# A change to a kernel

A Trainium2 kernel in raw Bass. Each change is traced through the code before it is run; then its result is given, and at the end why.

## The inputs

From the reference program:

~~~python
D_MODEL = 1024
BATCH = 1
SEQ = 512
DEPTH = 2
N_A_LAYERS = DEPTH // 2
N_B_LAYERS = DEPTH - N_A_LAYERS
HG_HEADS = 8
HG_DIM = D_MODEL // HG_HEADS
HG_CHUNK = 32
SW_Q_HEADS = 16
SW_KV_HEADS = 4
SW_HEAD_DIM = D_MODEL // SW_Q_HEADS
SW_GROUP = SW_Q_HEADS // SW_KV_HEADS
SW_WINDOW = 128
REL_BUCKETS = 32
REL_MAX_DIST = 128
FFN_DIM = 2816
CONV_WIDTH = 3
ALPHA = (2.0 * DEPTH) ** 0.25
BETA = (8.0 * DEPTH) ** -0.25
LN_EPS = 1e-5
RMS_EPS = 1e-6
DEPTH_2 = 1
HEAD_DIM = 64
MIX_WIDTH = D_MODEL
POOL_WIDTH = MIX_WIDTH // 4
POOL_GROUPS = 4
POOL_GROUP_DIM = POOL_WIDTH // POOL_GROUPS
POOL_WINDOWS = (2, 4, 8, 16)
FOX_WIDTH = MIX_WIDTH // 2
FOX_HEADS = FOX_WIDTH // HEAD_DIM
MEM_HEADS = 4
MEM_WIDTH = MEM_HEADS * HEAD_DIM
N_MEM = 256
Q_BLOCK = 128
EPS = 1e-6
SPLIT_SIZES = (POOL_WIDTH, POOL_WIDTH, FOX_WIDTH, FOX_WIDTH, FOX_WIDTH, FOX_HEADS, FOX_WIDTH, MEM_WIDTH, MEM_WIDTH)
IN_WIDTH = sum(SPLIT_SIZES)
_drawn_inputs = setup_inputs
def setup_inputs(seed=0):
    out = dict(first_inputs(seed))
    for name, value in second_inputs(seed + 1).items():
        if name != "x":
            out[name + "_2"] = value
    return out
def setup_inputs(seed=0):
    import zlib
    import numpy as np
    out = dict(_drawn_inputs(seed))
    spreads = {}
    factors = {'hgrn_lb_logits': 4.292,
     'hgrn_gnorm_w': 8.0,
     'swa_sinks': 8.0,
     'rel_bias': 4.137,
     'ffn_conv_b': 8.0,
     'norm_g_2': 6.59,
     'pool_scale_2': 8.0,
     'fox_q_g_2': 8.0,
     'fox_k_g_2': 8.0,
     'mem_norm_g_2': 8.0,
     'mem_q_g_2': 8.0,
     'mem_k_g_2': 8.0}
    for name, (base, spread) in spreads.items():
        noise = np.random.default_rng([zlib.crc32(name.encode()), seed]).standard_normal(out[name].shape)
        drawn = base * np.exp(spread * noise) if base else spread * noise
        out[name] = __import__('jax').numpy.asarray(drawn.astype(out[name].dtype))
    for name, factor in factors.items():
        out[name] = (out[name] * factor).astype(out[name].dtype)
    return out
~~~

## The kernel

This version passes the check below. Parts that the changes do not touch are left out, as marked.

~~~python
from contextlib import ExitStack
import numpy as np
import concourse.bass as bass
from concourse import mybir
F32 = mybir.dt.float32
F32R = mybir.dt.float32r
U32 = mybir.dt.uint32
ALU = mybir.AluOpType
ACT = mybir.ActivationFunctionType
AX_X = mybir.AxisListType.X
P = 128
D = 1024
KB = D // P
T = 512
TT = T // P
FFN = 2816
FB = FFN // P
DEPTH = 2
HEADS = 8
LEVELS = 7
BLK = 32
SWH = 16
MEM = 256
ALPHA = (2.0 * DEPTH) ** 0.25
LN_EPS = 1e-5
RMS_EPS = 1e-6
NEG = -1e30
# ... lines 28 to 33 stand in the diff
N_F0 = N_HO + 4
N_D0 = N_F0 + FB
N_KV = N_D0 + FB // 2
N_SO = N_KV + 6
N_F1 = N_SO + 4
N_D1 = N_F1 + FB
N_MEM = N_D1 + FB // 2
N_V = N_MEM + 2
N_QM = N_V + 2
N_FG = N_QM + 1
N_QK0 = N_FG + 1
N_GM = N_QK0 + 1
N_OUT = N_GM + 8
N_ALL = N_OUT + 4
# ... lines 48 to 54 left out
    for name, n in table:
        out[name] = (at, at + n)
        at += n
    return out, at
PCOL, NPAR = columns(PARAMS)
CCOL, NCON = columns(CONSTS)
def build(nc, stream, x_t, mem_t, params, consts, masks, sinks, rel_in, w_pool, out):
    bias_rows = nc.dram_tensor("bias_rows", (P, SWH, 2 * P), F32).ap()
    forget_rows = nc.dram_tensor("forget_rows", (8, T), F32).ap()
    bias_toeplitz = bass.AP(bias_rows.tensor, 0, [[SWH * 2 * P - 1, P], [2 * P, SWH], [1, 2 * P]])
    forget_bcast = [bass.AP(forget_rows.tensor, 2 * T * j, [[0, P], [T, 2], [1, T]]) for j in range(4)]
    sinks_bcast = bass.AP(sinks.tensor, 0, [[0, P], [1, SWH]])
    with ExitStack() as ctx:
        def sb(name, shape, dt=F32, scope=ctx):
# ... lines 69 to 74 stand in the diff
        H = sb("H", [P, KB, T])
        AH = sb("AH", [P, KB, T], F32R)
        AL = sb("AL", [P, KB, T], F32R)
        RAW = [sb(f"RAW{s}", [P, 2048]) for s in range(2)]
        WH = [sb(f"WH{s}", [P, 2048], F32R) for s in range(2)]
        WL = [sb(f"WL{s}", [P, 2048], F32R) for s in range(2)]
        PAR = sb("PAR", [P, NPAR])
        CON = sb("CON", [P, NCON])
        with ExitStack() as s:
            SQH, RH = sb("SQH", [P, T], F32, s), sb("RH", [P, T], F32, s)
# ... lines 85 to 94 stand in the diff
            MTB = sb("MTB", [P, 4, MEM], F32, s)
        INV = sb("INV", [P, 2, T])
        SINK3 = SINK[:, :].rearrange("p (o x b) -> p o x b", o=2, x=2)
        par = {k: PAR[:, a:b] for k, (a, b) in PCOL.items()}
        con = {k: CON[:, a:b] for k, (a, b) in CCOL.items()}
# ... lines 100 to 109 stand in the diff
            REL = sb("REL", [BUCKETS, SWH + 2 * P], F32, s)
# ... lines 111 to 118 stand in the diff
                DD = sb("DD", [P, 2, 2, T], F32, s1)
                QT = sb("QT", [P, 2, 2, T], F32, s1)
                KT_ = sb("KT_", [P, 2, 2, T], F32, s1)
                SS = sb("SS", [P, 2, TT, P], F32, s1)
                VV0 = sb("VV0", [P, TT, 2 * P], F32, s1)
                KK, BB, QQ, VV = (KK0, KK1), (BB0, BB1), (QQ0, QQ1), (VV0, VV1)
            with ExitStack() as s1:
                BIAS = sb("BIAS", [P, SWH, 2 * P], F32, s1)
                KT = sb("KT", [P, 2, T], F32, s1)
                VT = sb("VT", [P, TT, 2 * P], F32, s1)
                QB = sb("QB", [P, 8, T], F32, s1)
                PL = sb("PL", [P, 3, 4, 2 * P + 8], F32, s1)
                PT = sb("PT", [P, 2, 8, P], F32, s1)
            with ExitStack() as s1:
                sb("MS_GAP", [P, 40 * 256], F32, s1)
                MS = sb("MS", [P, KB, MEM], F32, s1)
# ... lines 135 to 160 left out
            TO = con["carry"]
        with ExitStack() as s:
            MH, ML = (sb(n, [P, KB, MEM], F32R, s) for n in ("MH", "ML"))
            with ExitStack() as s1:
                TN = sb("TN", [P, KB, T], F32, s1)
        with ExitStack() as s:
            WH4 = sb("WH4", [P, 2048], F32R, s)
            with ExitStack() as s1:
                RAW4 = sb("RAW4", [P, 2048], F32, s1)
            WL4, WH5 = sb("WL4", [P, 2048], F32R, s), sb("WH5", [P, 2048], F32R, s)
            with ExitStack() as s1:
                RAW5 = sb("RAW5", [P, 2048], F32, s1)
            WL5 = sb("WL5", [P, 2048], F32R, s)
        RAW += [RAW2, RAW3, RAW4, RAW5]
# ... lines 175 to 182 stand in the diff
                MR = sb("MR", [P, MEM], F32, s1)
            with ExitStack() as s1:
# ... lines 185 to 197 stand in the diff
        PIECES = ((0,), (1,), (2, 3), (4, 5), (6, 7))
        w_loaded = [sem("w_loaded0"), sem("w_loaded1")]
        e_loaded = [sem("e_loaded0"), sem("e_loaded1")]
        e_hi, e_lo = sem("e_hi"), sem("e_lo")
        w_hi, w_lo, hg_lo, w_used = sem("w_hi"), sem("w_lo"), sem("hg_lo"), sem("w_used")
        consts_in, rel_loaded, mem_loaded = sem("consts_in"), sem("rel_loaded"), sem("mem_loaded")
        x_loaded = [sem(f"x_loaded{q}") for q in range(len(PIECES))]
        first_loaded = [sem(f"first_loaded{q}") for q in range(len(PIECES) - 1)] + [w_loaded[0]]
        first_hi, first_lo, x_high, par_in = sem("first_hi"), sem("first_lo"), sem("x_high"), sem("par_in")
        x_back, inv_loaded = sem("x_back"), sem("inv_loaded")
        a_ready, ah_ready, o_ready, g_ready = sem("a_ready"), sem("ah_ready"), sem("o_ready"), sem("g_ready")
        m_ready, mh_ready = sem("m_ready"), sem("mh_ready")
        rel_mm, rows_made, rows_stored, bias_loaded = (sem(n) for n in ("rel_mm", "rows_made", "rows_stored", "bias_loaded"))
# ... lines 211 to 223 left out
        m_squared, m_added, m_summed, m_rstd, tm_made = (sem(n) for n in ("m_squared", "m_added", "m_summed", "m_rstd", "tm_made"))
# ... lines 225 to 245 left out
        LAST_UNITS = [("mem", b, (2 * h, 2 * h + 1)) for b in range(2) for h in range(2)] + \
# ... lines 247 to 254 left out
        def keys_in(unit):
            return 2 * P if unit[0] == "mem" else (unit[2][0] + 1) * P
        def gate_of(unit):
            return unit[1] if unit[0] == "mem" else (2, 3, 0, 1)[unit[1]]
        def mixed_row(unit):
            return 6 + unit[1] if unit[0] == "mem" else 2 + unit[1]
# ... lines 261 to 288 left out
        def cols_of(half):
            return slice(T // 2 * half, T // 2 * half + T // 2)
        block = ctx.enter_context(nc.Block())
        @block.sync
        def _(sp):
# ... lines 294 to 303 left out
            def load_loop(n0, count):
                skip = extras_before(n0 - 2)
                with sp.Fori(0, count // 2) as i:
# ... lines 307 to 312 left out
            for q, ks in enumerate(PIECES):
                part, ms = slice(256 * ks[0], 256 * ks[-1] + 256), slice(ks[0], ks[-1] + 1)
# ... lines 315 to 329 left out
            load_loop(N_F0 + 4, FB + 2)
# ... lines 331 to 347 left out
            load_loop(N_F1 + 4, FB + 2)
# ... lines 349 to 361 left out
        def _(pool):
            def split_cols(n, raw, w, skip):
                pool.wait_ge(w_hi, hi_done(n, skip))
                for q in range(4):
                    part = slice(512 * q, 512 * q + 512)
                    pool.tensor_tensor(WL[w][:, part], RAW[raw][:, part], WH[w][:, part].bitcast(F32),
                                       ALU.subtract).then_inc(w_lo, 1)
            def split_rows(n, raw, w, skip):
# ... lines 370 to 372 left out
                for q in range(4):
                    part = slice(256 * q, 256 * q + 256)
                    pool.tensor_tensor(wl[:, :, part], raw[:, :, part], wh[:, :, part].bitcast(F32),
                                       ALU.subtract).then_inc(w_lo, 1)
            def span(split, n0, count):
                skip = extras_before(n0)
                with pool.Fori(0, count // 2) as i:
# ... lines 380 to 384 left out
            span(split_cols, N_F0 + 2, FB - 2)
            span(split_rows, N_D0, FB // 2)
            span(split_cols, N_KV + 2, 4)
            span(split_rows, N_SO, 4)
            span(split_cols, N_F1 + 2, FB - 2)
            span(split_rows, N_D1, FB // 2)
# ... lines 391 to 393 left out
        def _(pe):
            def three(out_, wh, wl, xh, xl, start, stop, shared=False):
                pe.matmul(out_, wh, xh, start=start, stop=False, skip_group_check=shared)
                pe.matmul(out_, wh, xl, start=False, stop=False, skip_group_check=shared)
                return pe.matmul(out_, wl, xh, start=False, stop=stop, skip_group_check=shared)
# ... lines 399 to 406 left out
            def col_chunk(n, slot, banks, xh, xl, ms=(0, 1), ready=None, w=T, last=True, mid=None, ks=range(KB), skip=None):
                wh, wl = wcols(slot)
                for k in ks:
# ... lines 410 to 417 left out
                    for m in ms:
                        mm = three(banks[m][:, 0:w], wh[:, k, m * P:m * P + P], wl[:, k, m * P:m * P + P],
                                   xh[:, k], xl[:, k], k == 0, k == KB - 1)
                if last and ks[-1] == KB - 1:
                    mm.then_inc(w_used, 1)
            def tok_chunk(n, slot, outs, c0, c1, xh, xl, last=True, mid=None, ts=None):
                ts = ts or range(len(outs))
                wh, wl = wcols(slot)
                for t in ts:
                    if mid and t == 2:
                        mid()
                    for k in range(KB):
                        if t == 0 and k % 2 == 0:
                            lo_ready(n, k // 2)
                        mm = three(outs[t], xh[:, k, t * P:t * P + P], xl[:, k, t * P:t * P + P],
                                   wh[:, k, c0:c1], wl[:, k, c0:c1], k == 0, k == KB - 1)
                if last and ts[-1] == len(outs) - 1:
                    mm.then_inc(w_used, 1)
            def row_chunk(n, slot, j, xh, xl, first, last, ms=range(8), at=range(8), skip=None):
                wh, wl = wrows(slot)
                for m in ms:
                    if m % 2 == 0:
                        lo_ready(n, m // 2, skip)
                    for k in range(2):
                        xk = bass.ds(2 * j + k, 1)
                        mm = three(bk(at[m]), wh[:, k, m * P:m * P + P], wl[:, k, m * P:m * P + P],
                                   xh[:, xk].squeeze(1), xl[:, xk].squeeze(1), first and k == 0, last and k == 1)
                    if last and m < 7:
# ... lines 446 to 458 stand in the diff
                for n in (last - 1, last):
                    if idx in (0, 2):
                        pe.wait_ge(o_ready, 8 - 2 * (last - n) if idx == 0 else 16)
                    for p in LN_PAIRS[idx]:
                        lo_ready(n, p)
                        block(n, 0, 2 * p, n == last)
                        mm = block(n, 0, 2 * p + 1, n == last)
                        if n == last:
                            mm.then_inc(r_done, 1)
                for i, p in enumerate(LN_PAIRS[idx]):
                    pe.wait_ge(y_ready, 8 * idx + i + 1)
                    block(last - 1, 1, 2 * p, False)
                    block(last, 1, 2 * p, True)
                    if i == 1:
                        first_sums(idx, 0)
                    mm = block(last - 1, 1, 2 * p + 1, False)
                    if i == 3:
                        mm.then_inc(w_used, 1)
                    block(last, 1, 2 * p + 1, True).then_inc(w_used if i == 3 else r_done, 1)
                    if i == 1:
                        first_sums(idx, 1)
# ... lines 480 to 505 left out
            def next_chunks(idx):
                c0 = LN_LAST[idx] + 1
                ks = [2 * p + c for p in LN_PAIRS[idx] for c in range(2)]
                banks = {c0 + c: tuple(bk(2 * pair + m) for m in range(2)) for c, pair in enumerate(LN_NEXT[idx])}
                def part(n, half, places):
                    wh, wl = wcols(slot(n))
                    ts = cols_of(half)
                    for i in places:
# ... lines 514 to 520 left out
                        for m in range(2):
                            mm = three(banks[n][m][:, ts], wh[:, k, m * P:m * P + P], wl[:, k, m * P:m * P + P],
                                       AH[:, k, ts], AL[:, k, ts], i == 0, i == KB - 1)
                    if half == 1 and i == KB - 1:
# ... lines 525 to 537 left out
            def hgrn(it, last):
                kk, bb, qq, vv = KK[it % 2], BB[it % 2], QQ[it % 2], VV[it % 2]
                pair_a, pair_b = bank[2], bank[3]
                def level(lv):
                    out_ = pair_b if lv in (0, 3, 4, 6) else pair_a
# ... lines 543 to 545 left out
                    for h in range(2):
                        for c in range(TT):
                            cs = slice(c * P, c * P + P)
                            if lv < 2:
                                for b in range(0, P, 2 * m):
                                    early, late = (slice(c * P + b + x, c * P + b + x + m) for x in (0, m))
# ... lines 552 to 557 left out
                def turn_kd():
                    pe.wait_ge(kd_made, it + 1)
                    pe.wait_ge(level_picked, 8 * it + 1)
                    for h in range(2):
                        for c in range(TT - 1):
                            mm = pe.transpose(pair_b[:, h, c * P:c * P + P], KD[:, h, c * P:c * P + P], con["ident"])
                    mm.then_inc(kd_turned, 1)
                def chunk_states():
# ... lines 566 to 568 left out
                    for h in range(2):
                        for c in range(TT - 1):
                            mm = pe.matmul(pair_a[:, h, c * P:c * P + P], KD[:, h, c * P:c * P + P],
                                           vv[:, c, h * P:h * P + P], start=True, stop=True)
                    mm.then_inc(kv_mm, 1)
                def outputs():
                    pe.wait_ge(state_made, it + 1)
                    pe.wait_ge(level_picked, 8 * it + 8)
                    for h in range(2):
                        for c in range(TT):
                            cs = slice(c * P, c * P + P)
                            if c:
                                pe.matmul(pair_a[:, h, cs], ST[:, h, (c - 1) * P:c * P], QI[:, h, cs], start=True, stop=False)
                            mm = pe.matmul(pair_a[:, h, cs], vv[:, c, h * P:h * P + P], SS[:, h, c], start=c == 0, stop=True)
                    mm.then_inc(o_mm, 1)
                def sums():
                    pe.wait_ge(o_squared, it + 1)
                    for h in range(2):
                        mm = pe.matmul(pair_b[:, h], con["mean"], E1[:, h], start=True, stop=True)
# ... lines 588 to 606 left out
                def mixed(j, m):
                    if m == 0:
                        pe.wait_ge(gate_made, 4)
                    if m == 2:
                        pe.wait_ge(v_copied, 4)
                        pe.wait_ge(o_ready, 2 * j + 2)
                    row_chunk(N_HO + j, (N_HO + j) % 2, j, OH, OL, j == 0, False, ms=(m,))
# ... lines 614 to 677 left out
                tok_chunk(n, n % 2, outs, 0, 256, AH, AL, ts=ts)
            col_chunk(HG_F[0], 0, (bk(2), bk(3)), AH, AL, ready=(a_ready, 0))
            pe.wait_ge(rel_loaded, 32)
            pe.matmul(bk(7)[0:SWH, 0:2 * P], REL[:, 0:SWH], REL[:, SWH:SWH + 2 * P], start=True, stop=True).then_inc(rel_mm, 1)
            col_chunk(HG_Q[0], 1, (bk(0), bk(1)), AH, AL)
            pe.wait_ge(f_sig, 1)
            values(0, (0, 1, 2, 3))
            pe.wait_ge(consts_in, 64)
            for it in range(4):
                hgrn(it, it == 3)
            def mix_rest():
                pe.wait_ge(o_rstd, 4)
                pe.wait_ge(o_free, 4)
# ... lines 691 to 697 stand in the diff
                    n = n_in + 2 * j
                    if wait:
                        pe.wait_ge(u_read, FB * layer + 2 * j - 1)
                    col_chunk(n, s0, (bk(0), bk(1)), AH, AL, skip=skip)
                    pe.wait_ge(u_read, FB * layer + 2 * j)
                    col_chunk(n + 1, 1 - s0, (bk(2), bk(3)), AH, AL, skip=skip)
                pair(1, wait=False)
                with pe.Fori(2, FB // 2) as j:
                    pair(j)
                s1 = slot(n_down)
                def down(j, s):
                    pe.wait_ge(g_ready, 11 * layer + j + 1)
                    row_chunk(n_down + j, s, j, GH, GL, False, False, at=DOWN_BANK, skip=skip)
                pe.wait_ge(g_ready, 11 * layer + 1)
                row_chunk(n_down, s1, 0, GH, GL, True, False, ms=range(4), at=DOWN_BANK)
                pe.wait_ge(u_read, FB * (layer + 1))
                row_chunk(n_down, s1, 0, GH, GL, True, False, ms=range(4, 8), at=DOWN_BANK)
                with pe.Fori(0, 4) as i:
# ... lines 716 to 722 stand in the diff
            next_chunks(1)
            def sw_half(c, piece, m):
                if (piece, m) == (0, 0):
                    pe.wait_ge(qb_copied, c)
                n = SQ_CHUNK[c]
                wh, wl = wcols(slot(n))
                for k in (2 * piece, 2 * piece + 1):
                    if m == 0 and k % 2 == 0:
                        lo_ready(n, k // 2)
                    mm = three(bk(6 + m), wh[:, k, m * P:m * P + P], wl[:, k, m * P:m * P + P], AH[:, k], AL[:, k], k == 0, k == KB - 1)
                if (piece, m) == (3, 1):
                    mm.then_inc(w_used, 1)
            def sw_piece(c, piece):
# ... lines 736 to 742 left out
            def sw_mixed(j, ms):
                row_chunk(N_SO + j, slot(N_SO + j), j, OH, OL, j == 0, False, ms=ms, at=SO_BANK)
# ... lines 745 to 770 left out
            def sw_weigh(i):
                _, b, tiles = SW_UNITS[i]
                pe.wait_ge(pt_ready, i + 1)
                if i % 2 == 0 and b >= 2:
                    pe.wait_ge(o_ready, 8 + b - 1)
# ... lines 776 to 792 left out
            for u in range(16):
# ... lines 794 to 806 left out
                if u == 13:
                    pe.wait_ge(o_ready, 12)
# ... lines 809 to 817 left out
                    sw_piece(1, 2)
                if u == 1:
                    pe.wait_ge(v_copied_sw, 1)
                if u:
                    sw_weigh(u - 1)
                if u in (2, 6):
                    sw_half(2 + u // 6, 0, 0)
                    sw_half(2 + u // 6, 0, 1)
                if u == 10:
                    pe.wait_ge(qb_copied, 4)
                    pe.wait_ge(o_ready, 10)
            pe.wait_ge(pt_ready, 16)
            sw_weigh(15)
            sw_mixed(0, (4, 5))
# ... lines 832 to 838 stand in the diff
                ts = cols_of(half)
                for i, p in enumerate(LN_PAIRS[3]):
                    pe.wait_ge(h_squared, 4 * half + i + 1)
                    for c in range(2):
                        mm = pe.matmul(bk(6 + half)[:, ts], con["mean"], SQ2[:, half, i, c], start=i == 0 and c == 0, stop=i == 3 and c == 1)
                mm.then_inc(h_summed, 1)
            def head_sum(i):
                pe.wait_ge(n_squared, i + 1)
                pe.matmul(bk(5), con["mean64"], SQH[:, :], start=True, stop=True).then_inc(n_summed, 1)
            def half(n, m):
                wh, wl = wcols(slot(n))
                for k in range(KB):
                    if m == 0 and k % 2 == 0:
                        lo_ready(n, k // 2)
                    mm = three(bk(6 + m), wh[:, k, m * P:m * P + P], wl[:, k, m * P:m * P + P], AH[:, k], AL[:, k], k == 0, k == KB - 1)
# ... lines 854 to 866 left out
            def value(part, t):
                n = N_V + part
                wh, wl = (w[slot(n)][:, :].rearrange("p (k c) -> p k c", k=4) for w in (WH, WL))
                ts = slice(t * P, t * P + P)
# ... lines 871 to 881 left out
            def score(i):
# ... lines 883 to 885 left out
                if kind == "mem":
                    for t, n in enumerate(tiles):
                        for x in range(2):
                            rows = slice(64 * x, 64 * x + 64)
                            mm = pe.matmul(bk(x)[:, 256 * t:256 * t + 256], QMN[rows, b, n * P:n * P + P], KM[rows, b], start=True, stop=True)
                else:
# ... lines 892 to 894 left out
                    for x in range(2):
                        rows = slice(64 * x, 64 * x + 64)
# ... lines 897 to 920 left out
            def pool_map(b):
                pe.wait_ge(pool_w_loaded, 16)
                pe.wait_ge(pooled, 1)
                if b:
                    pe.wait_ge(o_ready, 22)
                pe.matmul(bk(5), WP[:, b], PD[:, b], start=True, stop=True).then_inc(pool_mm, 1)
            def mixed_out(j, ms):
                row_chunk(N_OUT + j, slot(N_OUT + j), OUT_PAIR[j], OH, OL, j == 0, j == 3, ms=ms, at=OUT_BANK)
# ... lines 929 to 962 left out
            for u in range(20):
# ... lines 964 to 990 left out
                if u == 18:
                    pe.wait_ge(sg_made, 5)
                    pe.wait_ge(o_ready, 18)
# ... lines 994 to 997 left out
            pe.wait_ge(o_ready, 20)
# ... lines 999 to 1002 left out
            pe.wait_ge(o_ready, 23)
# ... lines 1004 to 1008 left out
            pe.wait_ge(o_ready, 24)
            mixed_out(3, range(8))
        @block.scalar
        def _(act):
# ... lines 1013 to 1029 left out
            act.dma_start(ROWM[:, :], rel_in[BUCKETS:BUCKETS + SWH, SWH:]).then_inc(consts_in, 16)
            act.dma_start(REL[:, 0:SWH], rel_in[0:BUCKETS, 0:SWH]).then_inc(rel_loaded, 16)
            act.dma_start(REL[:, SWH:], rel_in[0:BUCKETS, SWH:]).then_inc(rel_loaded, 16)
            for q, ks in enumerate(PIECES):
                part = slice(256 * ks[0], 256 * ks[-1] + 256)
# ... lines 1035 to 1043 left out
            act.activation(LB[:, 2:4], LB[:, 2:4], ACT.Exp).then_inc(lb_exp, 1)
            act.dma_start(CON[:, :], consts[:, 0:NCON]).then_inc(consts_in, 16)
            act.dma_start(MASK[:, :, :], masks).then_inc(consts_in, 16)
            act.dma_start(SINK[:, :], sinks_bcast).then_inc(consts_in, 16)
# ... lines 1048 to 1053 left out
            def forget(it):
                act.preload_act_table_set("sigmoid_and_others")
                if it >= 2:
                    act.wait_ge(o_ready, 2 * it - 2)
                act.wait_ge(w_used, HG_F[it] + 1)
                act.activation(E1[:, :, :], bank[1][:, :, :], ACT.Sigmoid).then_inc(f_sig, 1)
# ... lines 1060 to 1062 left out
                act.activation(E1[:, :, :], E1[:, :, :], ACT.Ln).then_inc(lf_made, 1)
# ... lines 1064 to 1070 left out
            def gate(it):
                act.preload_act_table_set("silu_and_others")
                if it:
                    act.wait_ge(o_ready, 2 * it)
# ... lines 1075 to 1094 left out
            def hgrn(it, last):
# ... lines 1096 to 1115 left out
                act.activation(E1[:, :, :], bank[2][:, :, :], ACT.Square).then_inc(o_squared, 1)
                act.wait_ge(o_summed, it + 1)
                rstd(E1[:, :, :], bank[3][:, :, :], float(D // P), con["eps_rms"]).then_inc(o_rstd, 1)
# ... lines 1119 to 1122 left out
            act.dma_start(bias_rows.rearrange("t h j -> h t j"),
                          ROWS[:, :].unsqueeze(1).broadcast_to([SWH, P, 2 * P])).then_inc(rows_stored, 16)
# ... lines 1125 to 1141 left out
            def layer_norm(idx, g, b, load=None):
# ... lines 1143 to 1173 left out
                def high(half, p):
                    ts, ms = cols_of(half), slice(2 * p, 2 * p + 2)
# ... lines 1176 to 1230 left out
            def ffn(n_in, n_down, layer):
                with act.Fori(0, FB // 2) as j:
                    act.preload_act_table_set("silu_and_others")
                    act.wait_ge(u_read, FB * layer + 2 * j + 1)
                    act.activation(CB[:, :, :], CA[:, :, :], ACT.Silu).then_inc(a_silu, 1)
# ... lines 1236 to 1238 left out
                with act.Fori(0, 2) as j:
                    split_loop(n_down + 1, 2, j)
                    split_loop(n_down + 2, 2, j)
                if layer == 0:
# ... lines 1243 to 1245 left out
                if layer == 1:
                    act.wait_ge(tm_made, KB)
# ... lines 1248 to 1251 left out
                split_extra(N_KV + 1 if layer == 0 else N_MEM)
                split_next(n_down + 8)
                if layer == 0:
# ... lines 1255 to 1261 left out
            act.wait_ge(o_ready, 8)
# ... lines 1263 to 1274 left out
            def sw_expo(i):
# ... lines 1276 to 1278 left out
                for r in range(4):
                    row = PL[:, s, r, 0:2 * P + 1]
                    ins = act.activation(row, row, ACT.Exp, bias=NMAX[:, s, r:r + 1], accum_out=SUMS[:, s, r:r + 1])
# ... lines 1282 to 1286 left out
            def sw_query(c):
                pair = bank[1] if c == 0 else bank[3]
                act.wait_ge(w_used, SQ_CHUNK[c] + 1)
                act.activation(QB[:, 2 * c:2 * c + 2], pair[:, :, :], ACT.Copy).then_inc(qb_copied, 1)
# ... lines 1291 to 1320 left out
            def expo(i):
# ... lines 1322 to 1325 left out
                for r in range(2 * len(tiles)):
                    row = PL2[:, s, r // 2, 256 * (r % 2):256 * (r % 2) + 256] if kind == "mem" else PL2[:, s, r, 0:keys_in(LAST_UNITS[i])]
                    ins = act.activation(row, row, ACT.Exp, bias=NMAX[:, s, r:r + 1], accum_out=SUMS[:, s, r:r + 1])
# ... lines 1329 to 1336 left out
            def gate(j, second):
                act.preload_act_table_set("silu_and_others")
                act.wait_ge(w_used, E_CHUNK[j] + 1)
                if j == 2:
                    act.wait_ge(o_ready, 18)
# ... lines 1342 to 1414 left out
            for m in range(KB):
                act.wait_ge(out_ready, m + 1)
                act.dma_start(out[:, m], H[:, m]).then_inc(stored, 16)
            act.wait_ge(stored, 16 * KB)
        @block.vector
        def _(dve):
            for q, ks in enumerate(PIECES):
                part = slice(256 * ks[0], 256 * ks[-1] + 256)
                dve.wait_ge(first_hi, q + 1)
                dve.tensor_tensor(WL[0][:, part], RAW[0][:, part], WH[0][:, part].bitcast(F32), ALU.subtract).then_inc(first_lo, 1)
                for m in ks:
                    dve.wait_ge(x_high, m + 1)
                    dve.tensor_tensor(AL[:, m], H[:, m], AH[:, m].bitcast(F32), ALU.subtract).then_inc(a_ready, 1)
            def split_lo(n):
                if n in BY_DVE:
# ... lines 1430 to 1433 left out
                    for half in range(2):
                        part = (slice(None), slice(None), slice(512 * half, 512 * half + 512)) if n >= N_HO else (slice(None), slice(1024 * half, 1024 * half + 1024))
                        dve.tensor_tensor(wl[part], raw[part], wh[part].bitcast(F32), ALU.subtract).then_inc(hg_lo, 1)
            dve.wait_ge(par_in, 16)
            lb = par["lb"].rearrange("p (l h) -> p l h", l=2)
            dve.tensor_tensor(LB[:, 0], lb[:, 0], lb[:, 1], ALU.max)
            dve.drain()
            for i in range(2):
                ins = dve.tensor_tensor(LB[:, 2 + i], lb[:, i], LB[:, 0], ALU.subtract)
# ... lines 1443 to 1449 left out
            dve.tensor_tensor(LB[:, 1], LB[:, 2], LB[:, 3], ALU.add)
            dve.drain()
            dve.reciprocal(LB[:, 1], LB[:, 1])
            dve.drain()
            dve.tensor_tensor(LB[:, 0], LB[:, 2], LB[:, 1], ALU.mult)
            dve.drain()
            dve.tensor_scalar(LB[:, 1], LB[:, 0], -1.0, 1.0, ALU.mult, ALU.add)
            dve.wait_ge(consts_in, 64)
            dve.wait_ge(rel_mm, 1)
            dve.tensor_tensor(ROWS[:, :], bk(7)[0:SWH, 0:2 * P], ROWM[:, :], ALU.add).then_inc(rows_made, 1)
            dve.drain()
            def forget(it):
                dve.wait_ge(f_sig, it + 1)
                for h in range(2):
                    col = slice(2 * it + h, 2 * it + h + 1)
                    dve.tensor_scalar(E1[:, h], E1[:, h], LB[:, 1, col], LB[:, 0, col], ALU.mult, ALU.add)
                dve.drain()
                dve.tensor_scalar(KK[it % 2][:, :, :], E1[:, :, :], -1.0, 1.0, ALU.mult, ALU.add)
                dve.drain()
                dve.tensor_scalar(E1[:, :, :], E1[:, :, :], TINY, None, ALU.max).then_inc(fg_made, 1)
            def scan(it):
                dve.wait_ge(lf_made, it + 1)
                for h in range(2):
                    ins = dve.tensor_tensor_scan(BB[it % 2][:, h], con["carry"], E1[:, h], 0.0, ALU.mult, ALU.add)
                ins.then_inc(b_made, 1)
                dve.drain()
            def shift(it, lv):
# ... lines 1477 to 1479 left out
                dve.tensor_tensor(d4[:, :, 1], b4[:, :, 1], mid, ALU.subtract)
                dve.tensor_tensor(d4[:, :, 0], mid, b4[:, :, 0], ALU.subtract).then_inc(level_shifted, 1)
# ... lines 1482 to 1491 left out
            def pick(it, lv):
# ... lines 1493 to 1495 left out
                dve.memset(PAD[:, :], 0.0)
                m = 64 >> lv
                if lv < 2:
# ... lines 1499 to 1501 left out
                    for x in range(64 // m):
                        keys = slice(2 * m * x, 2 * m * x + m)
# ... lines 1504 to 1515 left out
            def key_shift(it):
                b4 = BB[it % 2][:, :, :].rearrange("p h (c t) -> p (h c) t", t=P)
                dve.tensor_tensor(KD[:, :, :].rearrange("p h (c t) -> p (h c) t", t=P),
                                  b4[:, :, P - 1:P].broadcast_to([P, 8, P]), b4, ALU.subtract).then_inc(kd_shifted, 1)
            def states(it):
                dve.wait_ge(kv_mm, it + 1)
                dve.tensor_copy(ST[:, :, 0:P], bank[2][:, :, 0:P])
                for c in range(1, TT - 1):
                    dve.drain()
                    for h in range(2):
                        ins = dve.scalar_tensor_tensor(ST[:, h, c * P:c * P + P], ST[:, h, (c - 1) * P:c * P],
                                                       EB[:, h, c * P + P - 1:c * P + P], bank[2][:, h, c * P:c * P + P],
                                                       ALU.mult, ALU.add)
                ins.then_inc(state_made, 1)
            def normalise(it):
                dve.wait_ge(o_rstd, it + 1)
                dve.tensor_tensor(E1[:, :, :], bank[2][:, :, :], E1[:, :, :], ALU.mult).then_inc(o_free, 1)
                dve.drain()
# ... lines 1534 to 1544 stand in the diff
                    dve.wait_ge(o_mm, it)
                dve.tensor_tensor(QI[:, :, :], QQ[it % 2][:, :, :], EB[:, :, :], ALU.mult)
            def key_decay(it):
                dve.wait_ge(kd_exp, it + 1)
                dve.tensor_tensor(KD[:, :, :], KD[:, :, :], KK[it % 2][:, :, :], ALU.mult).then_inc(kd_made, 1)
            def hgrn(it, last):
                pick(it, 0)
                if it == 0:
                    query_decay(0)
                split_lo(HG_F[it + 1] if not last else N_HO)
                if it == 0:
                    key_decay(0)
                shift(it, 3)
                scale_qk(it, 2)
# ... lines 1559 to 1607 left out
            def extra_low(n):
                i, w = EXTRAS.index(n), slot(n)
                dve.wait_ge(e_hi, i + 1)
                for half in range(2):
                    part = slice(1024 * half, 1024 * half + 1024)
                    dve.tensor_tensor(WL[w][:, part], RAW[w][:, part], WH[w][:, part].bitcast(F32),
                                      ALU.subtract).then_inc(e_lo, 1)
            def layer_norm(idx):
# ... lines 1616 to 1645 left out
                def variance(half):
# ... lines 1647 to 1654 left out
                    dve.tensor_tensor(VAR[:, ts], second, VAR[:, ts], ALU.subtract)
                    dve.drain()
                    dve.tensor_scalar(VAR[:, ts], VAR[:, ts], 0.0, None, ALU.max).then_inc(var_made, 1)
                def centre(half, i):
                    y = block_of(i, half)
                    dve.tensor_tensor(y, y, both(MEAN[:, cols_of(half)]), ALU.subtract)
# ... lines 1661 to 1666 left out
                def low(half, i):
                    p, ts = pairs[i], cols_of(half)
                    for c in ((0, 1), (1, 2)) if i == 0 else ((0, 2),):
                        dve.wait_ge(ah_ready, 10 * idx + 5 * half + (c[1] if i == 0 else i + 2))
                        ms = slice(2 * p + c[0], 2 * p + c[1])
                        dve.tensor_tensor(AL[:, ms, ts], H[:, ms, ts], AH[:, ms, ts].bitcast(F32), ALU.subtract).then_inc(a_ready, 1)
# ... lines 1673 to 1679 left out
                def last_low(half, p):
                    ts, ms = cols_of(half), slice(2 * p, 2 * p + 2)
                    dve.wait_ge(ah_ready, 30 + 4 * half + p + 1)
                    dve.tensor_tensor(AL[:, ms, ts], TN[:, ms, ts], AH[:, ms, ts].bitcast(F32), ALU.subtract).then_inc(a_ready, 1)
# ... lines 1684 to 1761 left out
                    if i:
                        low(1, i - 1)
                low(1, 3)
            def ffn(layer, n_in, first):
                def conv(out_, src, ab, j):
                    for c in range(2):
                        blk = bass.ds(2 * j + c, 1)
                        tap = [CONVW[:, layer, t, ab, blk] for t in range(3)]
                        dve.tensor_scalar(out_[:, c], src[:, c], tap[2], CONVB[:, layer, ab, blk], ALU.mult, ALU.add)
                    for d in (1, 2):
                        dve.drain()
                        for c in range(2):
                            blk = bass.ds(2 * j + c, 1)
# ... lines 1775 to 1781 stand in the diff
                    dve.drain()
                    dve.wait_ge(a_silu, 11 * layer + j + 1)
                    dve.wait_ge(w_used, n_in + 2 + 2 * j)
                    conv(CA, bank[pair_b], 1, j).then_inc(u_read, 1)
# ... lines 1786 to 1798 stand in the diff
            ffn(0, N_F0, LN_NEXT[0])
            extra_low(N_KV)
            extra_low(N_KV + 1)
            dve.wait_ge(m_squared, 2)
            dve.tensor_tensor(MS[:, 0:4], MS[:, 0:4], MS[:, 4:8], ALU.add)
            dve.drain()
            dve.tensor_tensor(MS[:, 0:2], MS[:, 0:2], MS[:, 2:4], ALU.add)
            dve.drain()
            dve.tensor_tensor(MS[:, 0], MS[:, 0], MS[:, 1], ALU.add).then_inc(m_added, 1)
            layer_norm(1)
            BIAS5 = BIAS[:, :, :].rearrange("p (o x b) s -> p o x b s", o=2, x=2)
            def sw_logits(i):
                _, b, tiles = SW_UNITS[i]
                s = i % 3
# ... lines 1813 to 1821 left out
                for t in range(2):
                    lo = P if tiles[t] == 0 else 0
                    dve.scalar_tensor_tensor(rows[:, :, t, lo:2 * P], bank[0][:, :, 256 * t + lo:256 * t + 256], SCALE, bias[:, :, lo:],
                                             ALU.mult, ALU.add)
                dve.drain()
                dve.wait_ge(sink_put, i + 1)
                dve.tensor_reduce(nmax, rows[:, :, :, 0:2 * P + 1], AX_X, ALU.max, negate=True).then_inc(l_ready, 1)
            def sw_weights(i):
                s = i % 3
                dve.wait_ge(p_exp, i + 1)
                dve.reciprocal(RDEN[:, s], SUMS[:, s])
                dve.drain()
                for r in range(4):
                    ins = dve.tensor_scalar(PL[:, s, r, 0:2 * P], PL[:, s, r, 0:2 * P], RDEN[:, s, r:r + 1], None, ALU.mult)
# ... lines 1836 to 1846 stand in the diff
                if i + 1 < 16:
                    sw_logits(i + 1)
                if i >= 3 and i % 2:
                    sw_finish((i - 3) // 2)
                sw_weights(i)
            sw_finish(7)
            extra_low(N_F1 + 1)
            extra_low(N_F1)
            layer_norm(2)
            ffn(1, N_F1, LN_NEXT[2])
            dve.wait_ge(w_used, N_D1 + 6)
            dve.wait_ge(m_rstd, 1)
            for m in range(KB):
                dve.scalar_tensor_tensor(MT[:, m], (MTA if m < 4 else MTB)[:, m % 4], par["mem_g"][:, m:m + 1], MR[:, :],
                                         ALU.mult, ALU.mult).then_inc(tm_made, 1)
            for half in range(2):
                ms = slice(4 * half, 4 * half + 4)
                dve.wait_ge(mh_ready, half + 1)
                dve.tensor_tensor(ML[:, ms], MT[:, ms], MH[:, ms].bitcast(F32), ALU.subtract).then_inc(m_ready, 1)
# ... lines 1866 to 1883 left out
            dve.tensor_tensor(FG_[:, 2], FG_[:, 2], FG_[:, 1], ALU.subtract)
# ... lines 1885 to 1889 left out
            def pool_sums(part):
# ... lines 1891 to 1902 left out
                if part == 2:
# ... lines 1904 to 1909 left out
                    dve.tensor_tensor(PD[:, :, :], PD[:, :, :], PU[:, :, :], ALU.subtract).then_inc(pooled, 1)
            def pool_out(b):
# ... lines 1912 to 1915 left out
                dve.tensor_copy(OH[:, b], TP[:, :])
                dve.drain()
                dve.tensor_tensor(OL[:, b], TP[:, :], OH[:, b].bitcast(F32), ALU.subtract).then_inc(o_ready, 1)
                dve.drain()
            def logits(i):
# ... lines 1921 to 1933 left out
                else:
                    if tiles[0] == 0:
                        dve.wait_ge(f_bcast[b % 2], 16 * (b // 2 + 1))
                    dve.scalar_tensor_tensor(rows, bank[0][:, :, 0:w], SCALE, FBC[:, b % 2, :, 0:w], ALU.mult, ALU.subtract)
# ... lines 1938 to 1942 left out
            def weights(i):
# ... lines 1944 to 1948 left out
                for r in range(n_rows):
                    row = PL2[:, s, r // 2, w * (r % 2):w * (r % 2) + w] if kind == "mem" else PL2[:, s, r, 0:w]
                    ins = dve.tensor_scalar(row, row, RDEN[:, s, r:r + 1], None, ALU.mult)
# ... lines 1952 to 1957 left out
            def mix(i):
                row = mixed_row(LAST_UNITS[i])
                dve.drain()
                dve.tensor_copy(OH[:, row], TO)
                dve.drain()
                dve.tensor_tensor(OL[:, row], TO, OH[:, row].bitcast(F32), ALU.subtract).then_inc(o_ready, 1)
# ... lines 1964 to 1990 left out
            for m in range(KB):
# ... lines 1992 to 2041 left out
def kernel(**inputs):
# ... lines 2043 to 2055 left out
    ffn_in = [[[(256 * j, 256 * j + 256)], [(FFN + 256 * j, FFN + 256 * j + 256)]] for j in range(FB // 2)]
    heads = [8 * o + b + 4 * x for o in range(2) for b in range(4) for x in range(2)]
    for layer in range(2):
        if layer == 1:
# ... lines 2060 to 2064 left out
        for pair in ffn_in:
            parts += col_chunks(a["ffn_w_in"][layer], pair)
        parts += row_chunks(a["ffn_w_out"][layer])
# ... lines 2068 to 2093 left out
    rel_in = np.zeros((BUCKETS + SWH, SWH + 2 * P), np.float32)
    rel_in[0:BUCKETS, 0:SWH] = a["rel_bias"]
    rel_in[0:BUCKETS, SWH:] = hot
    rel_in[BUCKETS:, SWH:] = row_mask
# ... lines 2098 to 2101 left out
    arrays = {
        "stream": stream,
        "x_t": a["x"][0].reshape(T, KB, P).transpose(2, 1, 0),
        "mem_t": a["mem_2"][0].reshape(MEM, KB, P).transpose(2, 1, 0),
        "params": params, "consts": con, "masks": masks, "sinks": a["swa_sinks"].reshape(SWH),
# ... lines 2107 to 2111 left out
    out = nc.dram_tensor("out", (P, KB, T), F32, kind="ExternalOutput").ap()
# ... lines 2113 to 2116 left out
~~~

## The check

Each version is built for the chip and then run in the instruction-level simulator with its race detector on. The run must end, and the outputs must be finite and agree with the reference within bounds. A version can fail by a data race, a semaphore race, a deadlock, NaN or inf, wrong values, a read of memory that it has not written, or a refusal by the build. The simulator fills memory that was never written with NaN and refuses most reads of bytes that still belong to an earlier tile.

## Change 1, to the kernel above

~~~diff
--- before.py
+++ after.py
@@ -28,6 +28,7 @@
 TINY = 2.0 ** -64
 SCALE = 64 ** -0.5
 BUCKETS = 32
+NUDGE = 16
 POOL_WINDOWS = (2, 4, 8, 16)
 N_HG = 0
 N_HO = N_HG + 16
@@ -69,6 +70,10 @@
             return scope.enter_context(nc.sbuf_tensor(name, shape, dt))
         def sem(name):
             return ctx.enter_context(nc.semaphore(name))
+        SINK = sb("SINK", [P, SWH])
+        LB = sb("LB", [P, 4, 8])
+        SMALL = sb("SMALL", [P, 3, 3, 4])
+        PAD = sb("PAD", [P, 1])
         with ExitStack() as s:
             KK1, BB1, QQ1 = (sb(n, [P, 2, T], F32, s) for n in ("KK1", "BB1", "QQ1"))
             VV1 = sb("VV1", [P, TT, 2 * P], F32, s)
@@ -85,10 +90,6 @@
         with ExitStack() as s:
             MTA = sb("MTA", [P, 4, MEM], F32, s)
         MASK, SB = sb("MASK", [P, LEVELS - 1, P]), sb("SB", [P, 2, P])
-        SINK = sb("SINK", [P, SWH])
-        LB = sb("LB", [P, 4, 8])
-        SMALL = sb("SMALL", [P, 3, 3, 4])
-        PAD = sb("PAD", [P, 1])
         with ExitStack() as s:
             ST = sb("ST", [P, 2, 3 * P], F32, s)
         with ExitStack() as s:
@@ -100,10 +101,11 @@
         CONVW = par["conv_w"].rearrange("p (l t a j) -> p l t a j", l=2, t=3, a=2)
         CONVB = par["conv_b"].rearrange("p (l a j) -> p l a j", l=2, a=2)
         NMAX, SUMS, RDEN = (SMALL[:, i] for i in range(3))
+        sb("ROWS_SHIFT", [P, 48])
         with ExitStack() as s:
             sb("OH_HEAD", [P, 4, T], F32, s)
             PU = sb("PU", [P, 2, T], F32, s)
-            sb("OH_TAIL", [P, 2, T], F32, s)
+            sb("OH_TAIL", [P, 2 * T + 2 * NUDGE], F32, s)
             sb("OL_HEAD", [P, 4, T], F32, s)
             PS = sb("PS", [P, 2, T], F32, s)
         with ExitStack() as s:
@@ -111,8 +113,10 @@
             ROWS = sb("ROWS", [SWH, 2 * P], F32, s)
             ROWM = sb("ROWM", [SWH, 2 * P], F32, s)
         with ExitStack() as s:
-            OH = sb("OH", [P, KB, T], F32R, s)
-            OL = sb("OL", [P, KB, T], F32R, s)
+            OHX = sb("OH", [P, KB * T + NUDGE], F32R, s)
+            sb("OH_GAP", [P, NUDGE], F32, s)
+            OLX = sb("OL", [P, KB * T + NUDGE], F32R, s)
+            sb("OL_GAP", [P, NUDGE], F32, s)
             with ExitStack() as s1:
                 E1, E2, KK0, BB0, EB, QQ0, QI, KD = (
                     sb(n, [P, 2, T], F32, s1) for n in ("E1", "E2", "KK0", "BB0", "EB", "QQ0", "QI", "KD"))
@@ -175,8 +179,10 @@
         WH += [WH2, WH3, WH4, WH5]
         WL += [WL2, WL3, WL4, WL5]
         with ExitStack() as s:
-            GH = sb("GH", [P, FB, T], F32R, s)
-            GL = sb("GL", [P, FB, T], F32R, s)
+            GHX = sb("GH", [P, FB * T + NUDGE], F32R, s)
+            sb("GH_GAP", [P, NUDGE], F32, s)
+            GLX = sb("GL", [P, FB * T + 3 * NUDGE], F32R, s)
+            sb("GL_GAP", [P, NUDGE], F32, s)
             with ExitStack() as s1:
                 CA = sb("CA", [P, 2, T], F32, s1)
                 CB = sb("CB", [P, 2, T], F32, s1)
@@ -185,13 +191,19 @@
                 MEAN = sb("MEAN", [P, T], F32, s1)
                 VAR = sb("VAR", [P, T], F32, s1)
         with ExitStack() as s:
-            sb("MT_GAP", [P, 44 * 256], F32, s)
+            sb("MT_GAP", [P, 44 * 256 + 2 * NUDGE], F32, s)
             MT = sb("MT", [P, KB, MEM], F32, s)
         with ExitStack() as s:
-            sb("BEHIND2", [P, 48 * 256], F32, s)
+            sb("BEHIND2", [P, 48 * 256 + 4 * NUDGE], F32, s)
             SQ2 = sb("SQ2", [P, 2, 4, 2, T // 2], F32, s)
             SS2 = sb("SS2", [P, 2, 2, T // 2], F32, s)
             SY3 = sb("SY3", [P, 2, 2, T // 2], F32, s)
+        def plain_rows(buf, n):
+            return buf[:, 0:n * T].rearrange("p (k t) -> p k t", t=T)
+        def nudged_rows(buf, n, by=NUDGE):
+            return buf[:, (n - 4) * T + by:n * T + by].rearrange("p (k t) -> p k t", t=T)
+        OH, OL, GH, GL = plain_rows(OHX, KB), plain_rows(OLX, KB), plain_rows(GHX, FB), plain_rows(GLX, FB)
+        OHN, OLN, GHN, GLN = nudged_rows(OHX, KB), nudged_rows(OLX, KB), nudged_rows(GHX, FB), nudged_rows(GLX, FB, 3 * NUDGE)
         bank = [ctx.enter_context(nc.psum_tensor(f"pair{i}", [P, 2, T], F32)) for i in range(4)]
         def bk(i):
             return bank[i // 2][:, i % 2]
@@ -446,13 +458,13 @@
                         mm.then_inc(r_done, 1)
                 if ms[-1] == 7:
                     mm.then_inc(w_used, 1)
-            def last_rows(idx, j, xh, xl):
+            def last_rows(idx, xh, xl):
                 at, last = LN_AT[idx], LN_LAST[idx]
                 def block(n, half, m, done):
                     wh, wl = wrows(slot(n))
                     ts = cols_of(half)
                     for k in range(2):
-                        row = 2 * (j + n - last) + k
+                        row = 2 * (n - last + 1) + k
                         mm = three(bk(at[m])[:, ts], wh[:, k, m * P:m * P + P], wl[:, k, m * P:m * P + P],
                                    xh[:, row, ts], xl[:, row, ts], False, done and half == 0 and k == 1, shared=half == 1)
                     return mm
@@ -691,7 +703,7 @@
                 for j in range(2):
                     pe.wait_ge(o_ready, 2 * j + 2)
                     row_chunk(N_HO + j, (N_HO + j) % 2, j, OH, OL, j == 0, False, ms=range(4, 8))
-                last_rows(0, 3, OH, OL)
+                last_rows(0, OHN, OLN)
             def ffn(layer, n_in, n_down):
                 s0, skip = slot(n_in + 2), extras_before(n_in + 2)
                 def pair(j, wait=True):
@@ -716,7 +728,7 @@
                     down(2 * i + 1, 1 - s1)
                     down(2 * i + 2, s1)
                 pe.wait_ge(g_ready, 11 * layer + 11)
-                last_rows(1 + 2 * layer, 10, GH, GL)
+                last_rows(1 + 2 * layer, GHN, GLN)
             mix_rest()
             next_chunks(0)
             ffn(0, N_F0, N_D0)
@@ -832,7 +844,7 @@
             pe.wait_ge(o_ready, 16)
             sw_mixed(0, (6, 7))
             sw_mixed(1, (2, 3, 4, 5, 6, 7))
-            last_rows(2, 3, OH, OL)
+            last_rows(2, OHN, OLN)
             next_chunks(2)
             ffn(1, N_F1, N_D1)
             def rms_sums(half):
@@ -1534,11 +1546,12 @@
                 dve.wait_ge(gate_made, it + 1)
                 dve.scalar_tensor_tensor(E1[:, :, :], E1[:, :, :], par["gnorm"], E2[:, :, :], ALU.mult, ALU.mult)
                 dve.drain()
-                pair = slice(2 * it, 2 * it + 2)
-                dve.tensor_copy(OH[:, pair], E1[:, :, :])
+                oh, ol = (OH, OL) if it < 2 else (OHN, OLN)
+                r = 2 * (it % 2)
+                dve.tensor_copy(oh[:, r:r + 2], E1[:, :, :])
                 dve.drain()
                 for h in range(2):
-                    dve.tensor_tensor(OL[:, 2 * it + h], E1[:, h], OH[:, 2 * it + h].bitcast(F32), ALU.subtract).then_inc(o_ready, 1)
+                    dve.tensor_tensor(ol[:, r + h], E1[:, h], oh[:, r + h].bitcast(F32), ALU.subtract).then_inc(o_ready, 1)
             def query_decay(it):
                 dve.wait_ge(eb_exp, it + 1)
                 if it:
@@ -1775,7 +1788,7 @@
                             ins = dve.scalar_tensor_tensor(out_[:, c, d:T], src[:, c, 0:T - d], CONVW[:, layer, 2 - d, ab, blk],
                                                            out_[:, c, d:T], ALU.mult, ALU.add)
                     return ins
-                def unit(j, pair_a, pair_b):
+                def unit(j, pair_a, pair_b, gh=GH, gl=GL, row=0):
                     dve.drain()
                     dve.wait_ge(w_used, n_in + 1 + 2 * j)
                     conv(CA, bank[pair_a], 0, j).then_inc(u_read, 1)
@@ -1786,13 +1799,15 @@
                     dve.drain()
                     dve.tensor_tensor(CA[:, :, :], CA[:, :, :], CB[:, :, :], ALU.mult)
                     dve.drain()
-                    pair = bass.ds(2 * j, 2)
-                    dve.tensor_copy(GH[:, pair], CA[:, :, :])
+                    pair = bass.ds(2 * (j - row), 2)
+                    dve.tensor_copy(gh[:, pair], CA[:, :, :])
                     dve.drain()
-                    dve.tensor_tensor(GL[:, pair], CA[:, :, :], GH[:, pair].bitcast(F32), ALU.subtract).then_inc(g_ready, 1)
+                    dve.tensor_tensor(gl[:, pair], CA[:, :, :], gh[:, pair].bitcast(F32), ALU.subtract).then_inc(g_ready, 1)
                 unit(0, *first)
-                with dve.Fori(1, FB // 2) as j:
+                with dve.Fori(1, FB // 2 - 2) as j:
                     unit(j, 0, 1)
+                for j in (FB // 2 - 2, FB // 2 - 1):
+                    unit(j, 0, 1, GHN, GLN, FB // 2 - 2)
             extra_low(N_F0)
             extra_low(N_F0 + 1)
             layer_norm(0)
@@ -1836,11 +1851,12 @@
                 ins.then_inc(p_ready, 1)
             def sw_finish(b):
                 o = bk(4 + b % 2)
+                oh, ol = (OH[:, b], OL[:, b]) if b < 4 else (OHN[:, b - 4], OLN[:, b - 4])
                 dve.drain()
                 dve.wait_ge(pv_mm, 2 * b + 2)
-                dve.tensor_copy(OH[:, b], o)
+                dve.tensor_copy(oh, o)
                 dve.drain()
-                dve.tensor_tensor(OL[:, b], o, OH[:, b].bitcast(F32), ALU.subtract).then_inc(o_ready, 1)
+                dve.tensor_tensor(ol, o, oh.bitcast(F32), ALU.subtract).then_inc(o_ready, 1)
             dve.wait_ge(bias_loaded, 16)
             sw_logits(0)
             for i in range(16):
~~~

### Trace

1. The hunks in order.
- NUDGE = 16 is added.
- SINK, LB, SMALL and PAD move in front of the KK1 scope.
- `ROWS_SHIFT` (48 floats) is new. OH_TAIL grows by 32 floats.
- OH and OL become flat buffers, each 8T+16 floats with a 16-float gap (T = 512).
- GH becomes 22T+16 plus 16. GL becomes 22T+48 plus 16.
- MT_GAP grows by 32 and BEHIND2 by 64.
- Views OH/OL/GH/GL and OHN/OLN/GHN/GLN are defined.
- `last_rows` loses its row argument, and its three calls pass the N views.
- `normalise`, `unit` and `sw_finish` write rows 4..7 or 18..21 through the N views. The DVE loop shrinks to `Fori(1, FB // 2 - 2)`, followed by two unrolled units.

2. View bounds. OHN and OLN span 4·512+16 = 2064 to 4112, and the buffer holds 4112. GHN spans 18·512+16 = 9232 to 11280, and the buffer holds 11280. GLN spans 9264 to 11312, and the buffer holds 11264+48 = 11312. Each span divides into four rows of 512. Plain rows 0..3 end at 2048 and plain rows 0..17 end at 9216, so the views overlap neither. All four fit.

3. Is every PE row read under the view it was written with? In `last_rows`, `row = 2 * (n - last + 1) + k` gives 0,1 for `last - 1` and 2,3 for `last`. The old formula with j=3 gave 4,5 and 6,7; with j=10 it gave 18,19 and 20,21. These are the N rows. Before the last phase the plain reads are j = 0,1 in `mixed`, in `mix_rest` and in the printed `sw_mixed` calls (rows 0..3), and j = 0 then `down(2i+1)`, `down(2i+2)` for i = 0..3, so j = 1..8, rows 2..17. This agrees with the split.

4. Writers in layer 0. it=0 and it=1 write plain rows 0,1 and 2,3. it=2 has r=0 and writes OHN 0,1; it=3 has r=2 and writes OHN 2,3. `o_ready` still rises by two per it. `sw_finish(b)` takes plain rows for b = 0..3 and OHN[b-4] for 4..7. The drain between the tensor_copy and the subtract remains in both, covering the same-engine read after write for which the Trainium skill page on the Vector engine requires more than program order.

5. FFN writers. `unit(0)` writes rows 0,1. The loop j = 1..8 has row=0, so `bass.ds(2*j, 2)` gives rows 2..17. j = 9 gives ds(0,2) and j = 10 gives ds(2,2) on GHN/GLN. That is 1+8+2 = 11 increments of g_ready, a_silu waits up to 11·layer+11, and w_used waits of n_in+1+2j as before. Python integers already go through `conv` in unit(0). Subtraction on a loop value appears in `2 * j - 1`. Each unrolled unit starts with a drain, so CA is protected.

6. Last phase. `pool_out` and `mix` write plain OH/OL, and `mixed_out` reads plain OH/OL. They are consistent.

7. Front area. KK1, BB1, QQ1 and VV1 total 8T and lie on H, as before. MTA still overlays MASK and SB (1024 floats). MTB and ST still overlay INV. Moving SINK, LB, SMALL and PAD to the front leaves ST, MTB and INV where they were. No new overlap appears.

8. The common base area, in offsets from its start. OH plain is 0..8T. OHN is 4T+16..8T+16. OL starts at 8T+32. OLN is 12T+48..16T+48. The inner scopes start at 16T+64, so E1 clears OLN. PU stays at 4T. PS is at 12T+32, exactly plain OL row 4. GH starts at 0 and GHN ends at 22T+16. GL starts at 22T+32. GLN is 40T+80..44T+80, and CA and MEAN start at 44T+96. The buffers in each scope are disjoint.

9. Does MS, whose squares are summed right after ffn(0), reach rows that `last_rows(1)` reads? MS sits at 16T+64+20T = 36T+64 and ends at 40T+64. GLN starts at 40T+80. With a nudge of only 16, GLN would start at 40T+48 and be hit; the factor 3 prevents that. MS now covers part of GL rows 14..17 only, which chunks 7 and 8 read. If its first half were written after chunk 7 alone, it would touch the first 32 columns of row 16 (38T+32..38T+64). The wait in front of the squares is left out, so no fault is shown.

10. MT starts at 22T+32, which is GL row 0 as before. MT ends at 26T+32, inside rows 0..3. DVE waits for `w_used, N_D1 + 6`, so chunks 0..5 are finished by then.

11. SQ2, SS2 and SY3 run from 24T+64 to 36T+64 and now touch the first 32 columns of GL row 14. The visible SQ2 reads are the head sums after last_rows(3). Row 14 belongs to chunk 7, and by the Trainium skill page on TensorE matmuls complete in program order, so anything ordered after a last_rows increment is safe.

12. SW area. BIAS is 16T+64..24T+64, newly touching GL row 2 (chunk 1), which is long finished. KT, VT, QB, PL and PT all move by 64. In floats PT is 21664..23712 and MEAN/VAR are 22624..23648. MEAN still meets the last 128-block of PT slot 0 and slot 1; VAR stays in slot 1. It is the same pairing as before.

13. Slots 4 and 5 (WH4, WL4, WH5, WL5) cover 16T. If they start at the common base, they overlie GH rows 0..15, which are not moved. OHN row 3 would reach 16 floats into WH5, but OL row 0 was written there by `sw_finish(0)` much earlier. MH/ML and TN end at 8T and 16T, below 16T+64. The buffers of slots 2 and 3 and of the last phase are left out; if they are inside the OH scope, they move by 64 as a block, matching SQ2.

14. Space. MR's end moves from 48.5T to 48.5T+96, and the base moves by 48: about 576 bytes. With the OH scope, growth is 48+64 floats. PAR and CON widths are left out, so no total can be formed. The listed large buffers come to 52T + 48.5T = 100.5T, that is 205,824 bytes of about 212,992; some 7,000 bytes remain for PAR, CON and the small tiles.

15. Legality. All offsets are multiples of 4 bytes, as element alignment requires. The slices step within a partition with dim 0 intact. The matmul destinations and `shared` flags are unchanged.

16. Weighing. No printed line gives a mismatch of view, count or address. The riskiest new access is GLN beside MS, closed by `nudged_rows(GLX, FB, 3 * NUDGE)`, which starts 16 floats above MS. What remains is tight space and unseen aliases shifted by 64 floats. The forecast is a pass.

Verdict before the run: it passes the check (chance of passing: 80 in 100).

### Result

The version passed the check. It also gave the right result on a Trainium2 chip.

## Why change 1 passed

A near version failed with a data race:

~~~text
RaceCondition: Single-core race (core 0)
WRITE(MS) without proper synchronization with prior op READ(GL) which is PE instruction #3839, but this WRITE is only synchronized with PE instructions through #3819.
Prior Instruction I-3635 :  PE Matmult out=[dt.float32@pair0_set+512:[[1024, 128], [1, 256]]] in=[dt.float32r@GL_set+9232:[[11280, 128], [1, 256]], dt.float32r@WH1_set+640:[[2048, 128], [1, 128]]] start_tensor_calc=False stop_tensor_calc=False tile_size=(128, 128) tile_position=(0, 0) 
[cut]
~~~

From that version to this one:

~~~diff
--- before.py
+++ after.py
@@ -182,5 +182,5 @@
             GHX = sb("GH", [P, FB * T + NUDGE], F32R, s)
             sb("GH_GAP", [P, NUDGE], F32, s)
-            GLX = sb("GL", [P, FB * T + NUDGE], F32R, s)
+            GLX = sb("GL", [P, FB * T + 3 * NUDGE], F32R, s)
             sb("GL_GAP", [P, NUDGE], F32, s)
             with ExitStack() as s1:
@@ -201,8 +201,8 @@
         def plain_rows(buf, n):
             return buf[:, 0:n * T].rearrange("p (k t) -> p k t", t=T)
-        def nudged_rows(buf, n):
-            return buf[:, (n - 4) * T + NUDGE:n * T + NUDGE].rearrange("p (k t) -> p k t", t=T)
+        def nudged_rows(buf, n, by=NUDGE):
+            return buf[:, (n - 4) * T + by:n * T + by].rearrange("p (k t) -> p k t", t=T)
         OH, OL, GH, GL = plain_rows(OHX, KB), plain_rows(OLX, KB), plain_rows(GHX, FB), plain_rows(GLX, FB)
-        OHN, OLN, GHN, GLN = nudged_rows(OHX, KB), nudged_rows(OLX, KB), nudged_rows(GHX, FB), nudged_rows(GLX, FB)
+        OHN, OLN, GHN, GLN = nudged_rows(OHX, KB), nudged_rows(OLX, KB), nudged_rows(GHX, FB), nudged_rows(GLX, FB, 3 * NUDGE)
         bank = [ctx.enter_context(nc.psum_tensor(f"pair{i}", [P, 2, T], F32)) for i in range(4)]
         def bk(i):
~~~

The tightest place is MS against the last four GL rows. The base of MS moved with the OH and OL padding: it starts after `MS_GAP` at 8256 + 10240 = 18496 floats and ends at 20544. GL starts at 11296. With `GLN` built by `nudged_rows(GLX, FB, 3 * NUDGE)`, its first row starts at 11296 + 9216 + 48 = 20560, 16 floats above MS.

In the near version the nudge was 16, so that row started at 20528 and its first 16 floats lay under MS. The message shows this read: `GL_set+9232` is 9216 + 16, with row pitch 11280, the width of the old `GLX`. It is a half-row matmul, as in `last_rows`. The MS write was ordered only through PE #3819, while the GL read is #3839. The wait in front of the squares is left out; it likely covers the earlier down chunks and not `last_rows`.

In the kernel before the change MS ended exactly where GL row 18 began (40T), so that same wait was enough. The deciding rule comes from the message: bytes may be overwritten only once their reads are ordered before the write. The code supplies the addresses.

The trace in hindsight. The forecast was right. Step 9 decided it: it worked out MS 36T+64..40T+64, GLN at 40T+80, and even the failing start 40T+48 of a nudge of 16, which the near version's message confirms.

Step 11 has one slip: it calls the visible SQ2 reads "the head sums", but the printed SQ2 read stands in `rms_sums`, while `head_sum` reads SQH.

Step 9's doubt about the wait before the squares, step 11's ordering of the buffers on GL row 14, step 12's "long finished" and step 14's space total rested on left-out lines. The build and the race detector settle them for this version: it fits, and no race was reported. In step 11 the part that reaches row 14 is SY3 (34T+64..36T+64), whose uses are left out.

To carry over. When padding shifts a scratch buffer that overlays rows still being read, recompute both edges in floats and check that it reaches no row whose last reader comes after the writer's existing wait. Two buffers that used to abut exactly are the first to collide.
